# A change to a kernel

A Trainium2 kernel in Tile. Each change is traced through the code before it is run; then its result is given, and at the end why.

## The inputs

From the reference program:

~~~python
D_MODEL = 1024
BATCH = 1
SEQ = 1024
DEPTH = 2
DEC_BATCH = 1
DEC_SEQ = 32
PAST_LEN = 256
CHUNK = 64
N_MIXERS = 2
N_SGU_LAYERS = (DEPTH + 1) // 2
N_POOL_LAYERS = DEPTH // 2
D_SGU = 2 * D_MODEL
SGU_GROUPS = 8
SGU_GROUP_DIM = D_SGU // SGU_GROUPS
SGU_LEN = 128
POOL_WINDOWS = (2, 4, 8, 16)
POOL_GROUPS = len(POOL_WINDOWS)
POOL_GROUP_DIM = D_MODEL // POOL_GROUPS
POOL_MAX_W = max(POOL_WINDOWS)
POOL_STATE = POOL_MAX_W - 1
D_FF = 4 * D_MODEL
N_MOD = 6
EPS = 1e-6
kernel_name = "hybrid_sgu_pool_stream_encoder_step"
_drawn_inputs = setup_inputs
def setup_inputs(seed: int = 0) -> dict:
    key = jax.random.key(seed)
    ks = jax.random.split(key, 20)
    f32 = jnp.float32
    nrm = lambda k, shape, s=1.0: (jax.random.normal(k, shape, f32) * s)
    return {
        "x_prompt": nrm(ks[0], (BATCH, SEQ, D_MODEL)),
        "x_sample": nrm(ks[1], (DEC_BATCH, DEC_SEQ, D_MODEL)),
        "cache_pool": nrm(ks[2], (N_POOL_LAYERS, DEC_BATCH, POOL_STATE, D_MODEL)),
        "c_prompt": nrm(ks[3], (BATCH, D_MODEL)),
        "c_sample": nrm(ks[4], (DEC_BATCH, D_MODEL)),
        "g_norm": 1.0 + nrm(ks[5], (DEPTH, 4, D_MODEL), 0.05),
        "w_ada": nrm(ks[6], (DEPTH, D_MODEL, N_MOD * D_MODEL), 0.5 * D_MODEL ** -0.5),
        "b_ada": nrm(ks[7], (DEPTH, N_MOD * D_MODEL), 0.02),
        "sgu_w_in": nrm(ks[8], (N_SGU_LAYERS, D_MODEL, 2 * D_SGU), D_MODEL ** -0.5),
        "sgu_g_v": 1.0 + nrm(ks[9], (N_SGU_LAYERS, D_SGU), 0.05),
        "sgu_w_s": nrm(ks[10], (N_SGU_LAYERS, SGU_GROUPS, SGU_LEN, SGU_LEN), SGU_LEN ** -0.5),
        "sgu_b_s": 1.0 + nrm(ks[11], (N_SGU_LAYERS, SGU_GROUPS, SGU_LEN), 0.1),
        "sgu_w_out": nrm(ks[12], (N_SGU_LAYERS, D_SGU, D_MODEL), D_SGU ** -0.5),
        "pool_w_grp": nrm(ks[13], (N_POOL_LAYERS, POOL_GROUPS, POOL_GROUP_DIM, POOL_GROUP_DIM), POOL_GROUP_DIM ** -0.5),
        "pool_scale": 1.0 + nrm(ks[14], (N_POOL_LAYERS, D_MODEL), 0.1),
        "ffn_w_up": nrm(ks[15], (DEPTH, D_MODEL, D_FF), D_MODEL ** -0.5),
        "ffn_w_down": nrm(ks[16], (DEPTH, D_FF, D_MODEL), D_FF ** -0.5),
    }
def setup_inputs(seed=0):
    import zlib
    import numpy as np
    out = dict(_drawn_inputs(seed))
    spreads = {}
    factors = {}
    for name, (base, spread) in spreads.items():
        noise = np.random.default_rng([zlib.crc32(name.encode()), seed]).standard_normal(out[name].shape)
        drawn = base * np.exp(spread * noise) if base else spread * noise
        out[name] = __import__('jax').numpy.asarray(drawn.astype(out[name].dtype))
    for name, factor in factors.items():
        out[name] = (out[name] * factor).astype(out[name].dtype)
    return out
~~~

## The kernel

This version passes the check below. Parts that the changes do not touch are left out, as marked.

~~~python
from collections import deque
from contextlib import ExitStack
import concourse.bass as bass
import concourse.tile as tile
from concourse import mybir
from concourse.masks import make_identity
from concourse._compat import with_exitstack
F32 = mybir.dt.float32
F32R = mybir.dt.float32r
AF = mybir.ActivationFunctionType
ALU = mybir.AluOpType
AX = mybir.AxisListType
P = 128
D = 1024
KB = D // P
SEQ = 1024
DEC = 32
SGU = 2048
FF = 4096
EPS = 1e-6
HALO = 16
NV = 2
TILES = [(0, 384, 0), (384, 384, 0), (768, 256, DEC)]
NT = len(TILES)
W_SLOTS = 16
RAW_SLOTS = 3
# ... lines 27 to 53 left out
):
    nc = tc.nc
    act = nc.scalar.activation
    mm = nc.tensor.matmul
    time = {"pe": 0.0, "dve": 0.0}
# ... lines 59 to 69 left out
    tt = on_dve(nc.vector.tensor_tensor, 0.16, 930.0)
    stt = on_dve(nc.vector.scalar_tensor_tensor, 0.16, 840.0)
    ts = on_dve(nc.vector.tensor_scalar, 0.1, 930.0)
    def pool(name, **kw):
        return ctx.enter_context(tc.tile_pool(name=name, bufs=1, reuse_waits="tile", **kw))
    const = pool("const")
    work = pool("work")
    small = pool("small")
    psum = pool("psum", space=bass.MemoryType.PSUM)
    dram = pool("dram", space=bass.MemoryType.DRAM)
    ncol = [p + s for _, p, s in TILES]
# ... lines 81 to 83 left out
    hh = [None] * NT
    hl = [None] * NT
# ... lines 86 to 97 left out
        for i, parts in enumerate(rows)
# ... lines 99 to 102 left out
    LAST = [(0, 0, P), (P, 0, P), (ncol[-1] - P, P - DEC, DEC)]
    xsd = dram.tile([DEC, KB, P // DEC, ncol[-1]], F32, name="xsd")
    ident = const.tile([P, P], F32, name="ident")
    make_identity(nc, ident)
    onesr = const.tile([P, P], F32R, name="ones")
# ... lines 108 to 110 left out
    ones = onesr.bitcast(F32)
# ... lines 112 to 124 left out
    def A(t, kb, c0=0, w=None):
        w = ncol[t] - c0 if w is None else w
        return acc[t][:, kb, HALO + c0 : HALO + c0 + w]
    def room(part, t, name, dtype=F32):
        return work.tile([P, KB, ncol[t]], dtype, tag=f"h{part}{t}", bufs=1, name=name)
    def ps_up(name):
        return psum.tile([P, 512], F32, tag="pu", bufs=2, name=name)
    def ps_dn(name):
        return psum.tile([P, 512], F32, tag="pd", bufs=3, name=name)
    def ps_ms(name):
        return psum.tile([P, 512], F32, tag="pm", bufs=3, name=name)
    def t_m(name):
        return work.tile([P, 384], F32, tag="m", bufs=3, name=name)
    def t_c(name):
        return work.tile([P, 384], F32, tag="c", bufs=3, name=name)
    def t_st(name):
        return small.tile([P, 4], F32, tag="st", bufs=6, name=name)
    def t_x(name, shape):
        return small.tile(shape, F32, tag="x3", bufs=3, name=name)
    def t_raw(name):
        return work.tile([P, 1024], F32, tag="raw", bufs=RAW_SLOTS, name=name)
    vec_rows = [t_m(f"row{i}") for i in range(3)]
    def load_vectors(queue, i, part):
        at = sum(k for _, k in rows[i][: part.start])
        for ap, k in rows[i][part]:
            queue.dma_start(vec_rows[i][at : at + k, :P], ap)
            at += k
    csil = small.tile([P, KB, NV], F32, name="csil")
    csil32 = work.tile([P, NV, 256], F32, tag="aa", bufs=2, name="csil32").rearrange(
        "p v (k m) -> p (v k) m", m=32
    )[:, 0:KB, :]
    def turn_conditions():
        raw = vec_rows[2]
# ... lines 158 to 164 left out
    def turn_vectors():
        for raw, v in zip(vec_rows, vecs):
            n = v.shape[1]
            pt = ps_ms("rowT")
            nc.tensor.transpose(pt[:, :n], raw[:n, :P], ident[:n, :n])
            nc.vector.tensor_copy(v, pt[:, :n])
# ... lines 171 to 176 left out
    ssx = small.tile([P, 9], F32, name="ssx")
    nc.vector.memset(ssx, 1.0)
    shift = small.tile([P, 2, 2, KB, NV], F32, name="shift")
    coef = small.tile([P, 2, 4, NV, KB], F32, name="coef")
    stream = []
    witem = {}
    def add_w(key, ap, shape):
        stream.append(("w", key, ap, shape))
    def add_ada(l, j):
        sl, q = j // 2, j % 2
        ada_last[(l, sl)] = len(stream)
        stream.append(
            (
                "ada",
                (l, sl, q),
                w_ada[l][q * 512 : (q + 1) * 512, sl * 256 : (sl + 1) * 256].rearrange(
                    "(k p) f -> p k f", p=P
                ),
                (4, 256),
            )
        )
    ada_last = {}
    def add_wide(l, j):
        sl, q = j // 4, j % 4
        ada_last[(l, 2 * sl)] = ada_last[(l, 2 * sl + 1)] = len(stream)
        stream.append(
            (
                "wide",
                (l, sl, q),
                w_ada[l][q * 256 : (q + 1) * 256, sl * 512 : (sl + 1) * 512].rearrange(
                    "(k p) f -> p k f", p=P
                ),
# ... lines 209 to 223 stand in the diff
        else:
            ap = x_sample[0]
        stream.append(("x", b, ap, None))
    def v_item(p, q):
        return (
            ("v", p, q),
            sgu_w_in[0][q * 256 : (q + 1) * 256, SGU + p * 512 : SGU + (p + 1) * 512].rearrange(
                "(k p) f -> p k f", p=P
            ),
            (2, 512),
        )
    def w_vpiece(p):
        for q in range(4):
            add_w(*v_item(p, q))
    def w_groups(n):
        gs, _ = mixes[n]
        for g in gs:
            for k in range(2):
                f = 2 * g + k
                add_w(
# ... lines 244 to 256 left out
    def w_chunk(n):
        l, c, _ = passes[n]
# ... lines 259 to 265 left out
        for q in range(4):
            add_w(
# ... lines 268 to 273 left out
    every = list(range(NT))
# ... lines 275 to 277 left out
    passes += [(1, c, [t]) for t in every for c in range(4)]
    passes += [(1, c, every) for c in range(4, 6)]
    passes += [(1, c, every[:-1]) for c in (6, 7)]
    passes += [(1, c, [NT - 1]) for c in (6, 7)]
    rest = []
    def some_ada(n):
# ... lines 284 to 303 stand in the diff
    w_vpiece(1)
    rest += [(add_ada, 0, j) for j in range(16, 40)] + [(add_wide, 0, j) for j in range(40, 48)]
    some_ada(8)
    for p in range(2, 4):
        w_vpiece(p)
        some_ada(8)
# ... lines 310 to 316 left out
    for n, (l, c, tiles) in enumerate(passes):
        w_chunk(n)
        if l == 0:
            some_ada(12 if len(tiles) > 1 else 4 if c in (4, 5) and tiles == every[:1] else 0)
        elif len(tiles) > 1:
            some_ada(4)
    some_ada(99)
    worder = [s[1] for s in stream if s[0] == "w"]
    wpos = {k: i for i, k in enumerate(worder)}
    wdone = set()
    raws = {}
    loads = {}
    state = {"issued": 0, "next": 0, "raw": 0, "used": 0, "folds": 0}
# ... lines 330 to 343 stand in the diff
            kind, key, ap, shape = stream[k]
            if in_raw(k):
                if state["raw"] == RAW_SLOTS:
                    return
# ... lines 348 to 354 stand in the diff
                nr = P if key < 8 else DEC
                i = nc.sync.dma_start(
                    r[:nr], ap.rearrange("t (k n) -> t k n", n=P)
                )
            else:
                i = nc.sync.dma_start(r.rearrange("p (a b) -> p a b", a=shape[0]), ap)
            raws[k] = r
            loads[key] = i.ins
            state["issued"] += 1
    def do_w(key, r):
        wh = work.tile([P, 1024], F32R, tag="W", bufs=W_SLOTS, name="wh_" + "_".join(map(str, key)))
        wl = work.tile([P, 1024], F32R, tag="W", bufs=W_SLOTS, name="wl_" + "_".join(map(str, key)))
        act(out=wh, in_=r, func=AF.Copy)
        witem[key] = (wh, wl)
        if key[:2] == ("v", 0):
            late_lo.append(lambda: tt(out=wl, in0=r, in1=wh.bitcast(F32), op=ALU.subtract))
        else:
            tt(out=wl, in0=r, in1=wh.bitcast(F32), op=ALU.subtract)
    late_lo = []
    ada_acc = {}
    def ada_finish(l, which, k0, view):
        nk = view.shape[1]
        b = bT[:, l * 48 + which * 8 + k0 : l * 48 + which * 8 + k0 + nk]
        b = b.unsqueeze(2).broadcast_to([P, nk, NV])
        if which in (0, 3):
            tt(out=shift[:, l, which // 3, k0 : k0 + nk, :], in0=view, in1=b, op=ALU.add)
            return
        cf = {1: 0, 2: 1, 4: 2, 5: 3}[which]
        c = coef[:, l, cf, :, k0 : k0 + nk]
        tt(out=c.rearrange("p v k -> p k v"), in0=view, in1=b, op=ALU.add)
        stt(
            out=c,
            in0=c,
            scalar=1.0 if cf in (0, 2) else 0.0,
            in1=g_of(l, cf)[:, k0 : k0 + nk].unsqueeze(1).broadcast_to([P, NV, nk]),
            op0=ALU.add,
            op1=ALU.mult,
        )
    def gather(name, parts):
        pa = ps_ms(name)
        for a, x in enumerate(parts):
            n = x.shape[1] * x.shape[2]
            mm(
                pa[32 * a : 32 * a + 32, :n].rearrange("p (i j) -> p i j", i=x.shape[1]),
                squares,
                x,
                start=True,
                stop=True,
                tile_position=(0, 32 * a),
                skip_group_check=True,
            )
        return pa
    pe_folds = []
    def do_ada_pe(l, sl, q, r):
        if q == 0:
            ada_acc[0] = ps_ms(f"ada{l}_{sl}")
        pa = ada_acc[0]
        for c in range(4):
            mm(
                pa[32 * c : 32 * c + 32, :256],
                csil32[:, 4 * q + c, :],
# ... lines 416 to 418 left out
                tile_position=(0, 32 * c),
                skip_group_check=True,
# ... lines 421 to 423 left out
        s = t_m(f"adas{l}_{sl}")
        nc.vector.transpose(out=s[:, :256], in_=pa[:, :256])
        def fold():
            x = s[:, :256].rearrange("p (h a j) -> p a h j", h=2, a=4)
            pb = gather(f"adat{l}_{sl}", [x[:, a, :, 0:NV] for a in range(4)])
# ... lines 429 to 454 stand in the diff
        if q == 0:
            aas = [
                work.tile([P, 512], F32, tag="aa", bufs=2, name=f"aa{l}_{sl}_{w}_{i}")
                for i in range(nq // 2)
            ]
            ada_acc[0] = [aas[v * nq // 4][:, v * w % 512 :][:, :w] for v in range(NV)]
            ada_acc["tiles"] = aas
        aa = ada_acc[0]
        for c in range(8 // nq):
            for v in range(NV):
                x = r[:, c * w : (c + 1) * w]
                k = csil[:, 8 // nq * q + c, v : v + 1]
                if q == 0 and c == 0:
                    ts(aa[v], x, k, None, op0=ALU.mult)
                else:
                    stt(out=aa[v], in0=x, scalar=k, in1=aa[v], op0=ALU.mult, op1=ALU.add)
        if q < nq - 1:
            return
        ns = D // w
# ... lines 474 to 478 left out
        for j, x in enumerate(ada_acc["tiles"]):
            time["dve"] += 0.1 + 512 / 930.0
            nc.vector.transpose(out=r[:, j * 512 : (j + 1) * 512], in_=x)
        nb = w // DEC
        time["dve"] += 0.1 + 2 * w / 930.0
        nc.vector.tensor_reduce(
            out=sums[:, :, i * nb : (i + 1) * nb],
            in_=r[:, : 2 * w].rearrange("p (v b j) -> p v b j", v=NV, j=DEC),
            op=ALU.add,
# ... lines 488 to 491 left out
        state["folds"] += 1
        def fold():
            state["folds"] -= 1
            x = sums.rearrange("p v (k a) -> p a v k", a=4)
            pa = gather(f"ada{l}_{which}", [x[:, a] for a in range(4)])
            ada_finish(l, which, 0, pa[:, : NV * KB].rearrange("p (v k) -> p k v", v=NV))
        defer(fold, fold_lag[0])
    fold_lag = [3.0]
    def defer(step, us=None):
        at = 0.0 if us is None else max(time["pe"], time["dve"]) + us
        deferred.append((at, step))
    def run_deferred(force=False):
        n = len(deferred)
# ... lines 505 to 511 stand in the diff
            in_=r[:nr],
# ... lines 513 to 519 stand in the diff
        for half in range(2):
            pt = ps_ms(f"xT{b}_{half}")
            for i in range(4):
                k = half * 4 + i
                nc.tensor.transpose(
                    pt[:, i * nr : (i + 1) * nr], r[:nr, k, :], ident[:nr, :nr]
                )
            dst = acc[t][:, half * 4 : half * 4 + 4, HALO + c0 : HALO + c0 + nr]
            src = pt[:, : 4 * nr].rearrange("p (a b) -> p a b", a=4)
            if half == 0 or t == 0:
# ... lines 530 to 542 stand in the diff
            return False
        if stream[k][0] == "w":
            i = wpos[stream[k][1]] - W_SLOTS // 2
            return i < 0 or worder[i] in wdone
        return True
    def stream_step():
        k = state["next"]
        kind, key, ap, shape = stream[k]
        issue()
        run_deferred(force=folds_hold(kind, key))
# ... lines 553 to 560 stand in the diff
            if k < first_ada:
                do_ada_pe(*key, r)
            else:
                do_ada(*key, r, 256)
        else:
            do_x(key, r)
        state["next"] += 1
        if in_raw(k):
            state["raw"] -= 1
        issue()
    def folds_hold(kind, key):
        if kind not in ("ada", "wide"):
            return False
        ns = 4 if kind == "ada" else 2
        return key[2] == 0 and key[1] % ns == 0 and state["folds"] > 1
    def stream_waits():
        kind, key = stream[state["next"]][:2]
        if kind == "w":
            return bool(fillers) and wpos[key] > state["used"] + 5 and time["dve"] > time["pe"] + 1.0
        if folds_hold(kind, key):
            return True
        return kind in ("ada", "wide") and time["dve"] > time["pe"] + 0.5
    def need_w(key):
        state["used"] = max(state["used"], wpos[key])
        while key not in witem:
            assert stream_ready(), key
            stream_step()
        return witem[key]
    def need_ada(l, which):
        k = max(ada_last[(l, which * 4 + i)] for i in range(4))
        while state["next"] <= k:
# ... lines 592 to 600 left out
    def pull(force=False):
# ... lines 602 to 612 left out
        try:
            step = next(f[1])
# ... lines 615 to 617 left out
        if step is True:
            sticky.append(f)
        elif step is not False:
            gates[f[0]] = max(time["pe"], time["dve"]) + step
        return True
    def weave(streams=1):
        if streams:
            n = 0
            run_deferred()
            while n < streams and stream_ready() and not stream_waits():
                stream_step()
                n += 1
        while time["dve"] < time["pe"] and fillers:
            if not pull():
                break
# ... lines 633 to 655 stand in the diff
            self.t, self.tag, self.n, self.split = t, tag, ncol[t], split
        def square(self, k, src=None):
            if k == 0:
                self.sq = room("l", self.t, f"sq_{self.tag}")
            sq = self.sq
            w = 1 if src is None else 2
            act(
                out=sq[:, k, :] if w == 1 else sq[:, k : k + 2, :],
                in_=A(self.t, k) if w == 1 else src,
                func=AF.Square,
            )
            if w == 1:
                for j in [k - 1] if k < 7 else [6, 7] if self.split else [6]:
                    if j == 1 and not self.split:
                        stt(
# ... lines 671 to 674 left out
                            op0=ALU.add,
                            op1=ALU.add,
# ... lines 677 to 685 left out
            if k + w == KB and self.split:
                self.parts = [
                    work.tile([P, 384], F32R, tag=g, bufs=3, name=f"s{g}_{self.tag}") for g in "cm"
# ... lines 689 to 715 left out
    def residual(st, l, cf, tag, out, store=True, stat=True):
# ... lines 717 to 726 left out
        for half in range(2):
            for k2 in (2 * half, 2 * half + 1):
                load(k2)
            for k2 in (2 * half, 2 * half + 1):
                for k in (2 * k2, 2 * k2 + 1):
                    for c0, w, v in segs[t]:
                        a = A(t, k, c0, w)
                        stt(
                            out=a,
                            in0=a,
                            scalar=coef[:, l, cf, v, k : k + 1],
                            in1=r[:, c0 : c0 + w],
                            op0=ALU.mult,
                            op1=ALU.mult,
                        )
                    yield True
                a = acc[t][:, 2 * k2 : 2 * k2 + 2, HALO:]
                tt(out=a, in0=a, in1=xos[k2], op=ALU.add)
                if stat:
                    st2.square(2 * k2, a)
                yield k2 % 2 == 0
        if store:
            nc.sync.dma_start(xd[t], acc[t][:, :, HALO:])
        out.append(st2)
    def modulate(st, l, cf, sh, keep=False):
        t = st.t
        got = []
# ... lines 754 to 764 stand in the diff
                x = A(t, k, c0, w)
                a = t_m(f"mt{t}_{k}_{v}")[:, :w] if keep else x
                stt(
                    out=a,
                    in0=x,
                    scalar=coef[:, l, cf, v, k : k + 1],
                    in1=r[:, c0 : c0 + w],
                    op0=ALU.mult,
                    op1=ALU.mult,
                )
                xs.append(a)
            for a, (k, c0, w, v) in zip(xs, part):
                b = shift[:, l, sh // 3, k, v : v + 1]
                act(out=hh[t][:, k, c0 : c0 + w], in_=a, func=AF.Identity, bias=b, scale=1.0)
            for a, (k, c0, w, v) in zip(xs, part):
                stt(
                    out=hl[t][:, k, c0 : c0 + w],
                    in0=a,
                    scalar=shift[:, l, sh // 3, k, v : v + 1],
                    in1=hh[t][:, k, c0 : c0 + w].bitcast(F32),
                    op0=ALU.add,
                    op1=ALU.subtract,
                )
            yield False
    def first_norm(t):
        n = ncol[t]
        nb = 3
        cp = t_c(f"r_h0_{t}")
        got = []
        yield from spread(t, ssx[:, 3 * t : 3 * t + nb], f"h0_{t}", got, cp)
# ... lines 795 to 800 stand in the diff
        for i, (wh, wl, rh, rl) in enumerate(terms):
# ... lines 802 to 807 stand in the diff
        if b < 8:
            t, c0, m = min(b // 3, 2), (b - 3 * min(b // 3, 2)) * P, P
        else:
            t, c0, m = 2, 256, DEC
        for k in ks:
            wh, wl = need_w(("v", p, k // 2))
            o = (k % 2) * 512
            if b == 8:
                a = hs[k // 4][:, k % 4, :]
                tick(0.46)
                mm(ps[: 2 * m, :], a, wh[:, o : o + 512], start=k == 0, stop=False)
                mm(ps[: 2 * m, :], a, wl[:, o : o + 512], start=False, stop=k == KB - 1)
                if k % 2 == 1:
                    w_finish(("v", p, k // 2))
                continue
            tick(0.69)
            a_h = hh[t][:, k, c0 : c0 + m]
            a_l = hl[t][:, k, c0 : c0 + m]
            mm(ps[:m, :], a_h, wh[:, o : o + 512], start=k == 0, stop=False)
            mm(ps[:m, :], a_h, wl[:, o : o + 512], start=False, stop=False)
            mm(ps[:m, :], a_l, wh[:, o : o + 512], start=False, stop=k == KB - 1)
    def v_end(ps, p, b):
# ... lines 830 to 836 stand in the diff
        act(out=vt[:m, :], in_=z[:m, :], func=AF.Gelu_apprx_tanh)
        act(out=ps[:m, :], in_=vt[:m, :], func=AF.Square, accum_out=ssqv[:m, b, p : p + 1])
        nc.sync.dma_start(vd[b * P : b * P + m, p * 512 : (p + 1) * 512], vt[:m, :])
    def statistics(h):
        while next(h) != "statistics":
            pass
    def stream_to(kind, key):
        k = max(i for i, s in enumerate(stream) if s[0] == kind and s[1] == key)
        while state["next"] <= k:
# ... lines 846 to 852 stand in the diff
            for k in ks:
                wh, wl = witem[("v", 0, k // 2)]
                tick(0.23 if second else 0.46)
                a_h, a_l = hh[t][:, k, c0 : c0 + P], hl[t][:, k, c0 : c0 + P]
                w = slice(k % 2 * 512, k % 2 * 512 + 512)
                for a in (a_h,) if second else (a_h, a_l):
                    mm(
                        early_ps[b],
                        a,
                        (wl if second else wh)[:, w],
                        start=k == 0 and a is a_h and not second,
                        stop=k == KB - 1 and second,
                    )
# ... lines 866 to 969 stand in the diff
    for half in range(2):
        x = work.tile([P, 384], F32R, tag="rr", bufs=2, name=f"hs{half}")[:, : 8 * DEC].rearrange(
            "p (k n) -> p k n", k=4
        )
        ks = slice(4 * half, 4 * half + 4)
# ... lines 975 to 992 stand in the diff
        ps = ps_dn(f"pv{p}_{b}")
        v_mm(ps, p, b, range(KB))
        v_end(ps, p, b)
        if p == 2 and b < NT:
            with tc.issue_after(loads[("v", 2, 3)]):
# ... lines 998 to 1001 left out
    def sgu_state():
        for q in range(4):
# ... lines 1004 to 1009 left out
            stt(
# ... lines 1011 to 1025 left out
    def t_hid(kind, name):
        return work.tile([P, 384], F32R, tag="h" + kind, bufs=5, name=name)
    def split(dst_hi, dst_lo, src, n):
        act(out=dst_hi[:, :n], in_=src[:, :n], func=AF.Copy)
        tt(out=dst_lo[:, :n], in0=src[:, :n], in1=dst_hi[:, :n].bitcast(F32), op=ALU.subtract)
# ... lines 1031 to 1036 left out
    def up_terms(wkey, t):
        wh, wl = need_w(wkey)
# ... lines 1039 to 1043 left out
    sgu = sgu_stack.enter_context(tc.tile_pool(name="sgu", bufs=1, reuse_waits="tile"))
    def sgu_group(g):
        wt = sgu.tile([P, P], F32, tag="wt", bufs=2, name=f"wt{g}")
        nc.sync.dma_start(wt, sgu_w_s[0, g])
        bb = sgu.tile([P, P], F32, tag="bs", bufs=2, name=f"bs{g}")
# ... lines 1049 to 1055 left out
    def sgu_item(p, t, mix, after):
        gs, tiles = mixes[p]
# ... lines 1058 to 1086 left out
        def up(g, k):
            if k == 0:
                inputs(g)
            ps = ps_up(f"pu{g}_{t}_{k}")
# ... lines 1091 to 1145 left out
        def down():
            for d in range(KB):
                ps = ps_dn(f"po{gs[0]}_{t}_{d}")
                terms = []
                for j, (a, b) in enumerate(hid):
                    wh, wl = need_w(("o", p, gs[j // 2], d // 4))
# ... lines 1152 to 1173 left out
    def ffn_item(p, t, after):
        l, c, tiles = passes[p]
# ... lines 1176 to 1178 left out
        def up(j):
            ps = ps_up(f"pf{l}_{c}_{t}_{j}")
# ... lines 1181 to 1189 left out
        def down():
            for d in range(KB):
                ps = ps_dn(f"pg{l}_{c}_{t}_{d}")
                wh, wl = need_w(("dn", p, d // 2))
# ... lines 1194 to 1221 left out
    def scale_last(d):
# ... lines 1223 to 1237 left out
        if d in (3, 4, 5):
            i, r0, nr = d - 3, LAST[d - 3][1], LAST[d - 3][2]
# ... lines 1240 to 1242 left out
        for c0, w, v in segs[t]:
# ... lines 1244 to 1247 left out
        for i, (c0, _, _) in enumerate(LAST):
# ... lines 1249 to 1266 left out
    for p, (gs, tiles) in enumerate(mixes):
# ... lines 1268 to 1273 left out
    def to_pool(st):
# ... lines 1275 to 1277 left out
        def run():
# ... lines 1279 to 1303 left out
            for k in range(KB):
                for c0, w, v in segs[t]:
# ... lines 1306 to 1315 left out
                    act(
# ... lines 1317 to 1319 left out
                        bias=shift[:, 1, 0, k, v : v + 1],
                        scale=1.0,
# ... lines 1322 to 1344 left out
            parts = [(acc[t][:, :, 0 : HALO + npr], npr, 0, "p")]
# ... lines 1346 to 1393 left out
            for g in range(4):
# ... lines 1395 to 1402 left out
                for e in range(2):
                    ps = ps_dn(f"pp{t}_{g}_{e}")
# ... lines 1405 to 1414 left out
        for p, (pl, c, tiles) in enumerate(passes):
# ... lines 1416 to 1424 left out
    def to_out(st):
# ... lines 1426 to 1432 left out
        def last():
            turn_last(KB - 2)
            pn = ps_dn("pn_last")
            nb = len(LAST)
            for k in (0, KB - 1):
                if k > 0:
                    turn_last(KB - 1)
                for i, (c0, _, _) in enumerate(LAST):
                    mm(
# ... lines 1442 to 1446 left out
                        skip_group_check=True,
# ... lines 1448 to 1506 left out
def kernel(**inputs):
# ... lines 1508 to 1516 left out
    for name in _INS:
        a = _np.ascontiguousarray(inputs[name])
        arrays[f"in_{name}_dram"] = a
        args.append(
            nc.dram_tensor(
# ... lines 1522 to 1524 left out
    for i, (shape, dtype) in enumerate(_OUTS):
        dt = _mybir.dt.from_np(_np.dtype(dtype))
        args.append(nc.dram_tensor(f"out_{i}_dram", shape, dt, kind="ExternalOutput").ap())
# ... lines 1528 to 1531 left out
~~~

## The check

Each version is built for the chip and then run in the instruction-level simulator with its race detector on. The run must end, and the outputs must be finite and agree with the reference within bounds. A version can fail by a data race, a semaphore race, a deadlock, NaN or inf, wrong values, a read of memory that it has not written, or a refusal by the build. The simulator fills memory that was never written with NaN and refuses most reads of bytes that still belong to an earlier tile. Tile gives a tile its slot at its first write; tiles of one tag take their slots in the order in which the code first writes them, while other ready work may be reordered; a deadlock over slots is found when the kernel is built.

## Change 1, to the kernel above

~~~diff
--- before.py
+++ after.py
@@ -209,15 +209,6 @@
                 (2, 512),
             )
         )
-    def add_col(f):
-        stream.append(
-            (
-                "col",
-                (0, f),
-                w_ada[0][:, f * P : (f + 1) * P].rearrange("(k p) f -> p k f", p=P),
-                (8, P),
-            )
-        )
     def add_x(b):
         if b < 8:
             ap = x_prompt[0, b * P : (b + 1) * P, :]
@@ -284,20 +275,16 @@
         for _ in range(min(n, len(rest))):
             add, l, j = rest.pop(0)
             add(l, j)
-    for b in range(3):
-        add_x(b)
-    add_col(KB)
-    add_col(0)
-    add_w(*v_item(0, 0))
-    add_col(KB + 1)
-    add_col(1)
-    for q in range(1, 4):
-        for j in (8 + 2 * q, 9 + 2 * q, 2 * q, 2 * q + 1):
+    for q in range(4):
+        if q == 0:
+            add_x(0)
+        for j in (8 + 2 * q, 9 + 2 * q):
             add_ada(0, j)
         add_w(*v_item(0, q))
-        if q == 1:
-            for b in range(3, 6):
-                add_x(b)
+        for b in ((1, 2), (3, 4), (), (5,))[q]:
+            add_x(b)
+    for j in range(8):
+        add_ada(0, j)
     first_ada = len(stream)
     for b in range(6, 9):
         add_x(b)
@@ -330,14 +317,23 @@
     deferred = []
     def in_raw(k):
         kind, key = stream[k][:2]
-        return kind not in ("x", "col") and not (kind == "ada" and k < first_ada)
-    x_rows = [
-        room("h", t, f"x_rows{t}")
-        .rearrange("p k n -> p (k n)")[:, : ncol[t] // P * D]
-        .rearrange("p (b k n) -> p b k n", k=KB, n=P)
-        for t in range(NT)
-    ]
+        return kind != "x" and not (kind == "ada" and k < first_ada)
     junk = room("l", NT - 1, "xsq")
+    x_room = {}
+    x_rows = {}
+    def x_place(b):
+        if b == 0:
+            x_room["x"] = room("h", 1, "x_rows0")
+        elif b in (3, 6):
+            x_room["x"] = room("h", NT - 1, f"x_rows{b}")
+        if b == 5:
+            r = work.tile([P, 1024], F32, tag="W", bufs=W_SLOTS, name="x_rows5")
+            return r.rearrange("p (k n) -> p k n", n=P)
+        if b == 8:
+            return junk[:, :, P : 2 * P]
+        at = b % 3 * D
+        flat = x_room["x"].rearrange("p k n -> p (k n)")
+        return flat[:, at : at + D].rearrange("p (k n) -> p k n", n=P)
     def issue():
         while state["issued"] < len(stream):
             k = state["issued"]
@@ -348,7 +344,7 @@
                 state["raw"] += 1
                 r = t_raw(f"raw{k}")
             elif kind == "x":
-                r = x_rows[key // 3][:, key % 3] if key < 8 else junk[:, :, P : 2 * P]
+                r = x_place(key)
             else:
                 r = work.tile([P, 1024], F32, tag="W", bufs=W_SLOTS, name=f"raw{k}")
             if kind == "x":
@@ -429,26 +425,6 @@
             ada_finish(
                 l, sl // 4, 2 * (sl % 4), pb[:, : 2 * NV].rearrange("p (k v) -> p k v", v=NV)
             )
-        pe_folds.append(fold)
-    def do_col(l, f, r):
-        pa = ps_ms(f"ada{l}_c{f}")
-        for k in range(KB):
-            c = k % 4
-            mm(
-                pa[32 * c : 32 * c + 32, :P],
-                csil32[:, k, :],
-                r[:, k * P : (k + 1) * P],
-                start=k < 4,
-                stop=k >= 4,
-                tile_position=(0, 32 * c),
-                skip_group_check=True,
-            )
-        s = t_m(f"adas{l}_c{f}")
-        nc.vector.transpose(out=s[:, :P], in_=pa[:, :P])
-        def fold():
-            x = s[:, :P].rearrange("p (h a j) -> p a h j", h=1, a=4)
-            pb = gather(f"adat{l}_c{f}", [x[:, a, :, 0:NV] for a in range(4)])
-            ada_finish(l, f // KB, f % KB, pb[:, :NV].rearrange("p (k v) -> p k v", v=NV))
         pe_folds.append(fold)
     def do_ada(l, sl, q, r, w):
         nq = w // 128
@@ -505,7 +481,8 @@
         while n > 0 and (force or deferred[0][0] <= time["pe"]):
             deferred.pop(0)[1]()
             n -= 1
-    def x_squares(b, r):
+    def x_squares(b):
+        r = x_rows[b]
         nr = P if b < 8 else DEC
         act(
             out=junk[:nr, :, :P],
@@ -513,7 +490,8 @@
             func=AF.Square,
             accum_out=ssx[:nr, b : b + 1],
         )
-    def x_turn(b, r):
+    def x_turn(b):
+        r = x_rows[b]
         t = min(b // 3, 2)
         c0 = (b - 3 * t) * P
         nr = P if b < 8 else DEC
@@ -530,13 +508,8 @@
                 nc.vector.tensor_copy(dst, src)
             else:
                 act(out=dst, in_=src, func=AF.Copy)
-    x_turns = deque()
     def do_x(b, r):
-        x_squares(b, r)
-        if b < 3:
-            x_turn(b, r)
-        else:
-            x_turns.append(lambda: x_turn(b, r))
+        x_rows[b] = r
     def stream_ready():
         k = state["next"]
         if k >= len(stream):
@@ -553,8 +526,6 @@
         r = raws.pop(k)
         if kind == "w":
             do_w(key, r)
-        elif kind == "col":
-            do_col(*key, r)
         elif kind == "wide":
             do_ada(*key, r, 512)
         elif kind == "ada":
@@ -633,23 +604,27 @@
     def finish(tag):
         while any(f[0] == tag for f in fillers):
             pull(True)
+    def diagonals(t, r0, blk, dg, tag):
+        pb = ps_ms(f"pb_{tag}")
+        for b, (c0, w) in enumerate(blk):
+            act(out=dg[:w, c0 : c0 + w], in_=ident[:w, :w], func=AF.Copy, scale=r0[:w, b : b + 1])
+        for b, (c0, w) in enumerate(blk):
+            mm(pb[:, c0 : c0 + w], ones[:w, :], dg[:w, c0 : c0 + w], start=True, stop=True)
+        return pb
+    def roots(r0, ms, q, ss):
+        ts(ms, ss, 1.0 / D, EPS, op0=ALU.mult, op1=ALU.add)
+        act(out=r0, in_=ms, func=AF.Abs_reciprocal_sqrt)
+        tt(out=q, in0=r0, in1=r0, op=ALU.mult)
+        stt(out=q, in0=q, scalar=-0.5, in1=ms, op0=ALU.mult, op1=ALU.mult)
+        stt(out=r0, in0=q, scalar=1.5, in1=r0, op0=ALU.add, op1=ALU.mult)
     def spread(t, ss, tag, out, dg):
         npr, nsm = TILES[t][1], TILES[t][2]
         blk = [(c * P, P) for c in range(npr // P)] + ([(npr, nsm)] if nsm else [])
         nb = len(blk)
         ms, r0, q = t_st(f"ms_{tag}"), t_st(f"r0_{tag}"), t_st(f"q_{tag}")
-        ts(ms[:, :nb], ss[:, :nb], 1.0 / D, EPS, op0=ALU.mult, op1=ALU.add)
-        act(out=r0[:, :nb], in_=ms[:, :nb], func=AF.Abs_reciprocal_sqrt)
-        tt(out=q[:, :nb], in0=r0[:, :nb], in1=r0[:, :nb], op=ALU.mult)
-        stt(out=q[:, :nb], in0=q[:, :nb], scalar=-0.5, in1=ms[:, :nb], op0=ALU.mult, op1=ALU.mult)
-        stt(out=r0[:, :nb], in0=q[:, :nb], scalar=1.5, in1=r0[:, :nb], op0=ALU.add, op1=ALU.mult)
+        roots(r0[:, :nb], ms[:, :nb], q[:, :nb], ss[:, :nb])
         yield False
-        pb = ps_ms(f"pb_{tag}")
-        for b, (c0, w) in enumerate(blk):
-            act(out=dg[:w, c0 : c0 + w], in_=ident[:w, :w], func=AF.Copy, scale=r0[:w, b : b + 1])
-        for b, (c0, w) in enumerate(blk):
-            mm(pb[:, c0 : c0 + w], ones[:w, :], dg[:w, c0 : c0 + w], start=True, stop=True)
-        out.append(pb)
+        out.append(diagonals(t, r0, blk, dg, tag))
         yield False
     class Stat:
         def __init__(self, t, tag, split=True):
@@ -754,11 +729,12 @@
         yield from st.finish(got)
         yield from apply(t, l, cf, sh, got[0])
     def apply(t, l, cf, sh, r, keep=False):
-        hh[t] = room("h", t, f"hh{l}_{cf}_{t}", F32R)
-        hl[t] = room("l", t, f"hl{l}_{cf}_{t}", F32R)
+        if not (keep and t < NT - 1):
+            hh[t] = room("h", t, f"hh{l}_{cf}_{t}", F32R)
+            hl[t] = room("l", t, f"hl{l}_{cf}_{t}", F32R)
         parts = [[(k, *seg) for seg in segs[t]] for k in range(KB)]
         if keep and len(segs[t]) == 1:
-            parts = parts[:2] + [parts[k] + parts[k + 1] for k in range(2, KB, 2)]
+            parts = [parts[k] + parts[k + 1] for k in range(0, KB, 2)]
         for part in parts:
             xs = []
             for k, c0, w, v in part:
@@ -795,6 +771,32 @@
         act(out=cp[:, :n], in_=got[0][:, :n], func=AF.Copy)
         yield "statistics"
         yield from apply(t, 0, 0, 0, cp, keep=True)
+    def scaled(t, ks, c0, w):
+        if hh[t] is None:
+            hh[t] = room("h", t, f"hx_{t}", F32R)
+            hl[t] = room("l", t, f"lx_{t}", F32R)
+        for k in ks:
+            act(
+                out=hh[t][:, k, c0 : c0 + w],
+                in_=A(t, k, c0, w),
+                func=AF.Copy,
+                scale=coef[:, 0, 0, 0, k : k + 1],
+            )
+        for k in ks:
+            stt(
+                out=hl[t][:, k, c0 : c0 + w],
+                in0=A(t, k, c0, w),
+                scalar=coef[:, 0, 0, 0, k : k + 1],
+                in1=hh[t][:, k, c0 : c0 + w].bitcast(F32),
+                op0=ALU.mult,
+                op1=ALU.subtract,
+            )
+    def full(t):
+        cp = t_c(f"r_h0_{t}")
+        pb = diagonals(t, rv[:, 3 * t : 3 * t + 3], [(c * P, P) for c in range(3)], cp, f"h0_{t}")
+        act(out=cp[:, : ncol[t]], in_=pb[:, : ncol[t]], func=AF.Copy)
+        yield False
+        yield from apply(t, 0, 0, 0, cp, keep=True)
     def products(ps, n, terms):
         last = len(terms) - 1
         tick(3 * len(terms) * (0.004 + n / 2265.0))
@@ -802,6 +804,10 @@
             mm(ps[:, :n], wh, rh, start=i == 0, stop=False)
             mm(ps[:, :n], wh, rl, start=False, stop=False)
             mm(ps[:, :n], wl, rh, start=False, stop=i == last)
+    rv = small.tile([P, 9], F32, name="rv")
+    rms = small.tile([P, 9, 2], F32, name="rms")
+    parts_of_shift = small.tile([P, KB, 2], F32R, name="parts_of_shift")
+    bias = []
     ssqv = small.tile([P, 9, 4], F32, name="ssqv")
     nc.vector.memset(ssqv, 1.0)
     def v_mm(ps, p, b, ks):
@@ -830,7 +836,10 @@
         m = P if b < 8 else DEC
         vt = t_x(f"vt{p}_{b}", [P, 512])
         z = ps
-        if b == 8:
+        if p == 0 and b < 6:
+            stt(out=vt, in0=ps, scalar=rv[:, b : b + 1], in1=bias[0], op0=ALU.mult, op1=ALU.add)
+            z = vt
+        elif b == 8:
             act(out=vt[:m, :], in_=ps[m : 2 * m, :], func=AF.Copy)
             tt(out=vt[:m, :], in0=vt[:m, :], in1=ps[:m, :], op=ALU.add)
             z = vt
@@ -846,7 +855,7 @@
             stream_step()
         run_deferred()
     early_ps = [(ps_dn if b < 3 else ps_up)(f"pv0_{b}") for b in range(5)]
-    h0, h1, h2 = (first_norm(t) for t in range(NT))
+    h2 = first_norm(NT - 1)
     def early_mm(bs, ks, second):
         for b in bs:
             t, c0 = b // 3, b % 3 * P
@@ -866,104 +875,160 @@
     def early_end(bs):
         for b in bs:
             v_end(early_ps[b], 0, b)
-    def column(f):
-        stream_to("col", (0, f))
     def slice_(sl):
         stream_to("ada", (0, sl, 1))
     def fold():
         pe_folds.pop(0)()
-    def turn_x():
-        while x_turns:
-            x_turns.popleft()()
+    def weights(p, q):
+        stream_to("w", ("v", p, q))
+    def shift_products():
+        x = shift[:, 0, 0, :, 0]
+        act(out=parts_of_shift[:, :, 0], in_=x, func=AF.Copy)
+        tt(
+            out=parts_of_shift[:, :, 1],
+            in0=x,
+            in1=parts_of_shift[:, :, 0].bitcast(F32),
+            op=ALU.subtract,
+        )
+        prow = ps_ms("prow")
+        for k in range(KB):
+            for w in witem[("v", 0, k // 2)]:
+                mm(
+                    prow[0:2, :],
+                    parts_of_shift[:, k, :],
+                    w[:, k % 2 * 512 : k % 2 * 512 + 512],
+                    start=k == 0 and w is witem[("v", 0, 0)][0],
+                    stop=k == KB - 1 and w is witem[("v", 0, 3)][1],
+                )
+        row = work.tile([P, 512], F32, tag="aa", bufs=2, name="shift_row")
+        act(out=row[0:2, :], in_=prow[0:2, :], func=AF.Copy)
+        return row
+    def spread_shift(row):
+        pbias = ps_ms("pbias")
+        mm(pbias, ones[0:2, :], row[0:2, :], start=True, stop=True)
+        bias.append(work.tile([P, 512], F32, tag="aa", bufs=2, name="shift_rows"))
+        act(out=bias[0], in_=pbias, func=AF.Copy)
     front, rear = (0, 1, 2), (3, 4)
     with tc.manual_schedule():
-        load_vectors(nc.scalar, 2, slice(0, 2))
+        load_vectors(nc.sync, 2, slice(0, 2))
         issue()
         load_vectors(nc.gpsimd, 0, slice(0, 1))
         load_vectors(nc.gpsimd, 1, slice(0, 1))
         load_vectors(nc.gpsimd, 2, slice(2, 4))
         act(out=vec_rows[2][64:80, P : P + 1], in_=epsT[64:80, :], func=AF.Silu)
         turn_conditions()
+        stream_to("x", 0)
+        x_turn(0)
+        turn_vectors()
+        slice_(4)
+        x_squares(0)
+        fold()
+        weights(0, 0)
+        scaled(0, (0, 1), 0, P)
+        late_lo.pop()()
+        early_mm((0,), (0, 1), False)
         stream_to("x", 2)
-        turn_vectors()
-        next(h0)
-        column(KB)
-        fold()
-        column(0)
-        statistics(h0)
-        fold()
-        stream_to("w", ("v", 0, 0))
-        next(h0)
-        early_mm(front, (0,), False)
-        late_lo.pop()()
-        column(KB + 1)
-        early_mm(front, (0,), True)
-        fold()
-        column(1)
-        fold()
-        next(h0)
-        early_mm(front, (1,), False)
-        early_mm(front, (1,), True)
+        x_turn(1)
+        early_mm((0,), (0, 1), True)
+        x_turn(2)
+        scaled(0, (0, 1), P, 2 * P)
+        early_mm((1, 2), (0, 1), False)
+        early_mm((1, 2), (0, 1), True)
+        x_squares(1)
         slice_(5)
         fold()
-        slice_(1)
-        fold()
-        stream_to("w", ("v", 0, 1))
-        next(h0)
+        weights(0, 1)
+        scaled(0, (2, 3), 0, 3 * P)
+        late_lo.pop()()
+        x_squares(2)
         early_mm(front, (2, 3), False)
-        late_lo.pop()()
+        stream_to("x", 4)
+        x_turn(3)
         early_mm(front, (2, 3), True)
-        stream_to("x", 5)
-        turn_x()
-        next(h1)
-        slice_(6)
-        statistics(h1)
-        fold()
-        next(h1)
-        next(h1)
+        x_turn(4)
+        scaled(1, (0, 1), 0, 2 * P)
         early_mm(rear, (0, 1), False)
         early_mm(rear, (0, 1), True)
-        slice_(2)
+        x_squares(3)
+        scaled(1, (2, 3), 0, 2 * P)
+        slice_(6)
         fold()
-        stream_to("w", ("v", 0, 2))
-        next(h0)
-        next(h1)
-        early_mm(front, (4, 5), False)
-        late_lo.pop()()
         early_mm(rear, (2, 3), False)
         early_mm(rear, (2, 3), True)
+        weights(0, 2)
+        scaled(0, (4, 5), 0, 3 * P)
+        late_lo.pop()()
+        x_squares(4)
+        early_mm(front, (4, 5), False)
+        scaled(1, (4, 5), 0, 2 * P)
         early_mm(front, (4, 5), True)
-        next(h1)
         slice_(7)
-        fold()
-        slice_(3)
         fold()
         early_mm(rear, (4, 5), False)
         early_mm(rear, (4, 5), True)
-        stream_to("w", ("v", 0, 3))
-        next(h0)
-        next(h1)
+        weights(0, 3)
+        scaled(0, (6, 7), 0, 3 * P)
+        late_lo.pop()()
         early_mm(front, (6, 7), False)
-        late_lo.pop()()
+        scaled(1, (6, 7), 0, 2 * P)
+        stream_to("x", 5)
+        x_squares(5)
+        x_turn(5)
+        early_mm(front, (6, 7), True)
+        roots(rv[:, 0:6], rms[:, 0:6, 0], rms[:, 0:6, 1], ssx[:, 0:6])
+        slice_(0)
+        fold()
         early_mm(rear, (6, 7), False)
-        early_mm(front, (6, 7), True)
         early_mm(rear, (6, 7), True)
+        scaled(1, range(KB), 2 * P, P)
+        slice_(1)
+        fold()
+        early_ps.append(ps_ms("pv0_5"))
+        early_mm((5,), range(0, 4), False)
+        early_mm((5,), range(0, 4), True)
+        slice_(2)
+        fold()
+        early_mm((5,), range(4, 6), False)
+        early_mm((5,), range(4, 6), True)
+        f0 = full(0)
+        next(f0)
+        slice_(3)
+        fold()
+        row = shift_products()
+        next(f0)
+        early_mm((5,), range(6, 8), False)
+        early_mm((5,), range(6, 8), True)
+        spread_shift(row)
         stream_to("x", 8)
-        while x_turns:
-            x_turns.popleft()()
+        weights(1, 0)
+        next(f0)
+        early_end((0, 1))
+        weights(1, 1)
+        next(f0)
+        for b in (6, 7, 8):
+            x_squares(b)
+            x_turn(b)
+        weights(1, 2)
+        next(f0)
+        weights(1, 3)
+        early_end((2, 3, 4, 5))
+        f1 = full(1)
+        next(f1)
+        ps = ps_dn("pv1_0")
+        v_mm(ps, 1, 0, range(KB))
         next(h2)
-        ps = ps_ms("pv0_5")
-        v_mm(ps, 0, 5, range(KB))
-        next(h2)
-        early_end((0,))
-        stream_to("w", ("v", 1, 1))
-        early_end((1, 2))
-        stream_to("w", ("v", 1, 2))
-        early_end((3,))
-        stream_to("w", ("v", 1, 3))
-        early_end((4,))
+        next(f1)
+        next(f1)
+        v_end(ps, 1, 0)
+        ps = ps_dn("pv1_1")
+        v_mm(ps, 1, 1, range(KB))
+        next(f1)
+        next(f1)
+        v_end(ps, 1, 1)
         statistics(h2)
-        v_end(ps, 0, 5)
+        ps = ps_dn("pv1_2")
+        v_mm(ps, 1, 2, range(KB))
+        v_end(ps, 1, 2)
         for _ in h2:
             pass
     hs = []
@@ -975,18 +1040,17 @@
         nc.vector.tensor_copy(x[:, :, 0:DEC], hh[NT - 1][:, ks, 256 : 256 + DEC])
         nc.vector.tensor_copy(x[:, :, DEC:], hl[NT - 1][:, ks, 256 : 256 + DEC])
         hs.append(x)
-    rv = small.tile([P, 9], F32, name="rv")
-    rms = small.tile([P, 9, 2], F32, name="rms")
     def v_rms(t):
         c = slice(3 * t, 3 * t + 3)
         x, m, q = rv[:, c], rms[:, c, 0], rms[:, c, 1]
         nc.vector.tensor_reduce(out=x, in_=ssqv[:, c, :], op=ALU.add, axis=AX.X)
         ts(m, x, 1.0 / SGU, EPS, op0=ALU.mult, op1=ALU.add)
-        act(out=x, in_=m, func=AF.Abs_reciprocal_sqrt)
+        act(out=x, in_=m, func=AF.Sqrt)
+        nc.vector.reciprocal(out=x, in_=x)
         tt(out=q, in0=x, in1=x, op=ALU.mult)
         stt(out=q, in0=q, scalar=-0.5, in1=m, op0=ALU.mult, op1=ALU.mult)
         stt(out=x, in0=q, scalar=1.5, in1=x, op0=ALU.add, op1=ALU.mult)
-    v_order = [(1, b) for b in range(6)] + [(p, b) for p in range(2) for b in range(6, 9)]
+    v_order = [(1, b) for b in range(3, 6)] + [(p, b) for p in range(2) for b in range(6, 9)]
     v_order += [(p, b) for p in range(2, 4) for b in range(9)]
     time["dve"] = time["pe"] + 8.0
     for p, b in v_order:
~~~

### Trace

1. The diff, hunk by hunk.
 - `add_col` and `do_col` go, along with the `pe_folds` use inside `do_col`.
 - The stream is rebuilt: x0, ada 8/9, `v(0,0)`, x1, x2, ada 10/11, `v(0,1)`, x3, x4, ada 12/13, `v(0,2)`, ada 14/15, `v(0,3)`, x5, ada 0..7, then x6..x8.
 - `x_place` replaces the three static `x_rows` rooms: tag `hh1` for blocks 0..2, tag `hh2` for 3/4 and again for 6/7, tag `W` for block 5, and `junk` for block 8.
 - `do_x` only records its row; `x_squares` and `x_turn` are called by hand.
 - `spread` is split into `roots` and `diagonals`.
 - `apply` with `keep` reuses `hh`/`hl` for t < 2, in four parts.
 - `scaled`, `full`, `shift_products` and `spread_shift` are new. `v_end` gains a scale by `rv` plus `bias[0]`.
 - The manual block is rewritten. `v_rms` uses Sqrt and `reciprocal`. `v_order` drops (1,0..2).

2. Extents of `x_place`. Tag `hh1` holds 8·384 = 3072 elements, and blocks 0..2 end at 3072. Tag `hh2` holds 8·288 = 2304, and blocks 3/4 or 6/7 end at 2048. `junk[:, :, P:2P]` is disjoint from the `[:P]` columns that `x_squares` writes. No access is out of bounds.

3. Is `x_rows0` overwritten by `hh[1]`, which shares tag `hh1`? The first `scaled(1, (0, 1), 0, 2 * P)` follows `x_turn(2)` and `x_squares(2)` in the code, so the last reads come first. This closes.

4. Arithmetic of the new path. `scaled` splits x·coef into hi and lo. `v_end` computes `ps * rv + bias`, with `rv` from `roots(... ssx[:, 0:6])` written before the first `early_end`. `shift_products` multiplies both parts of shift by both wh and wl into two PSUM rows, and `ones[0:2, :]` adds them. That equals (x·r·coef + shift)·W. `full(0)` rewrites `hh[0]` only after the block 0..2 products. `f0` is advanced five times (one copy, four parts), and `f1` also five times. Values close.

5. PSUM tag `pm`, three slots. `early_ps[5]` holds one from `slice_(1)` to `early_end((2, 3, 4, 5))`. Beside it, `ada`, `adat`, `prow`, `pb_h0`, `pbias` and `xT` tiles are each evacuated soon after, so two slots suffice. Tag `aa`: `csil32` is last read at `slice_(3)`, `shift_row` takes the other slot, and `shift_rows` takes the one freed. This closes.

6. Tag `W`, 16 slots: what does `issue()` take in advance? Only `if state["raw"] == RAW_SLOTS: return` stops it, and only on items for which `in_raw` holds. x items and ada items before `first_ada` are not counted. First call: x0, ada8, ada9, `v(0,0)` (raw 1), x1, x2, ada10, ada11, `v(0,1)` (raw 2), x3, x4, ada12, ada13, `v(0,2)` (raw 3), ada14, ada15, stop at `v(0,3)`. That is eight W tiles.

7. Middle trip: `weights(0, 0)`. By then `slice_(4)` has consumed ada8 and ada9, so two W slots can come free. `do_w` writes `wh` of `v(0,0)` by `act`. The `wl` write is put on `late_lo`. Then `state["raw"] -= 1` and `issue()` follow: `v(0,3)` takes a raw tile, and because x5 and ada0..7 are not counted they are issued at once, nine more W tiles. x6, x7 and x8 follow, and `v(1,0)` stops it at raw 3.

8. First-write order in tag W as the code writes it: ada8..ada15 (8), wh00 (9th), x5 (10th), ada0..ada7 (11th to 18th), then wl00 (19th), written only by `late_lo.pop()()` after `scaled(0, (0, 1), 0, P)`. Of the first 18, only ada8 and ada9 have had their last read. Live are ada10..15 (6), wh00, x5 and ada0..7 (8), which is 16. wl00 would be the 17th live tile.

9. What frees a slot for wl00? The nearest is ada10, read by the matmuls of `slice_(5)`. On PE those stand after `early_mm((0,), (0, 1), True)`, which reads wl00 through `(wl if second else wh)`. wh00 is read later by `early_mm((1, 2), ...)` and again by `shift_products`; x5 is read by `x_squares(5)`, ada0 by `slice_(0)`, all later. So the `tt` on DVE waits for a W slot, PE waits for that `tt`, and the release stands behind PE's wait. That is a cycle if PE keeps code order under `tc.manual_schedule()`.

10. A second cycle, independent of the count. The DMA for `v(0,3)` is the fourth raw tile and needs the slot of raw `v(0,0)`. That slot's last reader is the same late `tt` (`in0=r`). The x5 and ada0..7 DMAs are behind it on the sync queue. Tiles of tag W are first written in code order, so wl00 comes after x5 and ada0..7, which come after `v(0,3)`, which waits for wl00's `tt`.

11. Is the old stream free of this? There the first `issue()` takes cols and adas: 4 + 12 = 16 W tiles, exactly the tag. `column(KB)` and `column(0)` free two slots before wh00 and wl00. After `v(0,0)` the stream offers `v(0,3)`, then x6..x8, none in tag W, so the late `wl` has no W write ahead of it that depends on it. The constant of 16 is consistent with this count.

12. Could reordering escape it? If PE and DVE work were free, the ada10 matmuls could run early, since they need only `csil32`, their DMA and a `pm` slot. If slots were granted by readiness rather than code order, wl00 could take one of the eight slots then unused while sync is blocked. The first escape contradicts a hand-ordered block, and the second contradicts first writes in code order. The inner behaviour of `manual_schedule` is not printed, so some doubt remains.

13. Remaining places. x6 in tag `hh2` waits for `x_squares(4)`, whose inputs x4, `v(0,2)` and ada13 were all queued earlier on sync, so that wait alone is no cycle. At `weights(1, 3)` the W tag holds 8 + 8 tiles of `v(0)` and `v(1)`, exactly 16, with x5 and the adas already read. `reciprocal` on VectorE after Sqrt is the form the Trainium skill gives on its ScalarE page; it also says table sets may switch, which is only time.

14. Weighing. Data flow, extents, PSUM and values close. The W tag does not: the late low half of `v(0,0)` comes after nine uncounted prefetches in the same 16 slots, and both its slot and the prefetch queue depend on it. This is met when slots are allotted, before any run. The forecast is a slot deadlock found by the build.

Verdict before the run: it deadlocks (chance of passing: 25 in 100).

### Result

The version deadlocked.

~~~text
DeadlockException: Deadlock detected!
Tile bs2_3072 (needed by I-3073, InstDMACopy from kernel.py::1113) is waiting for a slot of tag 'bs' of pool 'sgu' (bufs=2); all of that tag's slots are held by bs0_2161, bs1_2165.
Tile raw16_220 (needed by I-221, InstDMACopy from kernel.py::356) is waiting for a slot of tag 'raw' of pool 'work' (bufs=3); all of that tag's slots are held by raw13_159, raw3_142, raw8_150.
Tile wt2_3070 (needed by I-3071, InstDMACopy from kernel.py::1111) is waiting for a slot of tag 'wt' of pool 'sgu' (bufs=2); all of that tag's slots are held by wt0_2159, wt1_2163.
If the tiles on a line above must be live at the same time, raise bufs= for their tag or give some of them another tag.
  line 1592, in kernel: with _tile.TileContext(nc) as tc:
~~~

## Trying a fix

Step 10 found it: `raw16` is `v(0,3)`; `raw3`, `raw8`, `raw13` are `v(0,0)` to `v(0,2)`. The late `tt` must release `raw3`. Step 9's W shortage needs curing too. The `bs2` and `wt2` waits are downstream. Release raw counts after that `tt`; cap W prefetch at eight.

~~~diff
--- before.py
+++ after.py
@@ -314,9 +314,12 @@
     raws = {}
     loads = {}
-    state = {"issued": 0, "next": 0, "raw": 0, "used": 0, "folds": 0}
+    state = {"issued": 0, "next": 0, "raw": 0, "ahead": 0, "used": 0, "folds": 0}
     deferred = []
     def in_raw(k):
         kind, key = stream[k][:2]
         return kind != "x" and not (kind == "ada" and k < first_ada)
+    def in_w(k):
+        kind, key = stream[k][:2]
+        return not in_raw(k) and (kind == "ada" or key == 5)
     junk = room("l", NT - 1, "xsq")
     x_room = {}
@@ -339,4 +342,8 @@
             k = state["issued"]
             kind, key, ap, shape = stream[k]
+            if in_w(k):
+                if state["ahead"] == W_SLOTS // 2:
+                    return
+                state["ahead"] += 1
             if in_raw(k):
                 if state["raw"] == RAW_SLOTS:
@@ -364,5 +371,9 @@
         witem[key] = (wh, wl)
         if key[:2] == ("v", 0):
-            late_lo.append(lambda: tt(out=wl, in0=r, in1=wh.bitcast(F32), op=ALU.subtract))
+            def low():
+                tt(out=wl, in0=r, in1=wh.bitcast(F32), op=ALU.subtract)
+                state["raw"] -= 1
+                issue()
+            late_lo.append(low)
         else:
             tt(out=wl, in0=r, in1=wh.bitcast(F32), op=ALU.subtract)
@@ -537,5 +548,7 @@
             do_x(key, r)
         state["next"] += 1
-        if in_raw(k):
+        if in_w(k):
+            state["ahead"] -= 1
+        if in_raw(k) and not (kind == "w" and key[:2] == ("v", 0)):
             state["raw"] -= 1
         issue()
~~~

The DMA of `v(0,3)` and every W tile behind it now follow wl00's first write. At most eight prefetched W tiles stand beside the eight halves of `v(0)`, exactly 16. The tight point is ada7, which takes the slot of x5; `x_squares(5)` and `x_turn(5)` need no later transfer, so it frees. A second fault in the rewritten block, in PSUM order or in left-out lines, could still show, but a pass is more likely. Chance of passing: 70 in 100.

The patched version passed the check.

The pass confirms that late release and cap together break the cycle; neither hunk was run alone, nor the patched version on a chip. The patch cures the fault for the check and keeps the new path. It gives up some run-ahead of x5, ada0..7 and `v(0,3)`. Counting only ada0..7 as raw tiles in `in_raw`, which was not tried, would not by count break the cycle: x5, in tag W and uncounted, would still stand behind `v(0,3)` on the queue and ahead of wl00 in the code. That the `bs2` and `wt2` waits are "downstream" is likely, but rests partly on left-out lines.

## Why change 1 failed

The rule is the check's own: tiles of one tag are first written in code order. So under `tc.manual_schedule()` a prefetch that waits for a delayed instruction must not be written before it when tiles of that instruction's output tag follow on the same queue and are also written before it. The version before the change also lowered its counter early, but between `v(0,3)` and the stop at `v(1,0)` stood only x6..x8, none of them in tag W.

On a chip. The build stops while the instructions are being ordered, so no program exists and nothing reaches a chip.

The trace in hindsight. The forecast of a slot deadlock was right, and step 10 decided it. Step 9's exhaustion, "waits for a W slot", is not what the message shows, as no W line is printed. By count the late release alone ends it at wl00, since x5 and ada0..7 are then written later; the cap bars a like exhaustion at `wl` of `v(0,1)`: without it ada12..15, the two `v(0,0)` tiles, x5 and ada0..7 make 15, `wh` the 16th and that `wl` the 17th, before `slice_(6)` frees ada12.

Step 12, "the eight slots then unused", is false: with ada8..15 and `wh00` held, 7 are unused; with ada8 and ada9 freed, 9.

Step 13, "`reciprocal` on VectorE after Sqrt is the form the Trainium skill gives", is false: the ScalarE page gives the reciprocal followed by a Sqrt. Step 13 also names `v(0,2)` and ada13 as inputs of `x_squares(4)`, which reads only x4 and merely stands after their uses in the code.

Step 12 admitted a guess about `manual_schedule`; the result settles that the second escape did not happen. It does not settle the first, because the cycle of step 10 does not turn on the order of the ada10 matmuls on PE.

To carry over. When a prefetch stream is reordered, look for a slot counter that falls before the last reader of its tile has been written in the code. List what is issued in between, and check that this reader waits for none of it, either for its data, through tiles of its output tag that are written first, or, under `tc.manual_schedule()`, behind an instruction written earlier on its engine that waits for it. The patch itself lowers `ahead` for x5 before `x_squares(5)` and `x_turn(5)` are written, which is safe because they wait for nothing issued in between.
